# A change to a kernel

A Trainium2 kernel in raw Bass. Each change is traced through the code before it is run; then its result is given, and at the end why.

## The inputs

From the reference program:

~~~python
D_MODEL = 1024
BATCH = 1
SEQ = 1024
DEPTH = 1
CTX_LEN = 256
GRID_W = 64
NORM_EPS = 1e-6
ROPE_BASE = 10000.0
Q_BLOCK = 128
GDN_HEADS = 4
GDN_DK = 128
GDN_DV = 128
GDN_CHUNK = 64
CONV_W = 5
GDN_WIDTH = GDN_HEADS * GDN_DV
GDN_QK = GDN_HEADS * GDN_DK
GDN_CONV_CH = 2 * GDN_QK + GDN_WIDTH
GDN_COLS = GDN_CONV_CH + GDN_WIDTH + 4 * GDN_HEADS
MLA_HEADS = 4
MLA_Q_RANK = 256
MLA_KV_RANK = 128
MLA_NOPE = 64
MLA_ROPE = 32
MLA_V = 64
MLA_WIDTH = MLA_HEADS * MLA_V
MLA_COLS = MLA_Q_RANK + MLA_KV_RANK + MLA_ROPE + MLA_WIDTH
MLA_SCALE = (MLA_NOPE + MLA_ROPE) ** -0.5
DIFF_HEADS = 4
DIFF_QK = 32
DIFF_V = 64
DIFF_WIDTH = DIFF_HEADS * DIFF_V
DIFF_QK_COLS = DIFF_HEADS * 2 * DIFF_QK
DIFF_COLS = 2 * DIFF_QK_COLS + 2 * DIFF_WIDTH
DIFF_SCALE = DIFF_QK ** -0.5
MIX_WIDTH = GDN_WIDTH + MLA_WIDTH + DIFF_WIDTH
IN_COLS = GDN_COLS + MLA_COLS + DIFF_COLS
kernel_name = 'hybrid_parallel_groups_dit_block'
_drawn_inputs = setup_inputs
def setup_inputs(seed: int = 0) -> dict:
    key = jax.random.key(seed)
    ks = jax.random.split(key, 20)
    L = DEPTH
    def nrm(k, shape, s):
        return jax.random.normal(k, shape, jnp.float32) * s
    dt = jnp.exp(jax.random.uniform(ks[11], (L, 2, GDN_HEADS), jnp.float32,
                                    minval=math.log(1e-3), maxval=math.log(1e-1)))
    return {
        'x': nrm(ks[0], (BATCH, SEQ, D_MODEL), 1.0),
        'c': nrm(ks[1], (BATCH, D_MODEL), 1.0),
        'ctx': nrm(ks[2], (BATCH, CTX_LEN, D_MODEL), 1.0),
        'c_ctx': nrm(ks[3], (D_MODEL,), 1.0),
        'ada_w': nrm(ks[4], (L, D_MODEL, 3 * D_MODEL), 0.5 * D_MODEL ** -0.5),
        'ada_b': nrm(ks[5], (L, 3 * D_MODEL), 0.01),
        'pre_gain': 1.0 + nrm(ks[6], (L, D_MODEL), 0.02),
        'post_gain': 1.0 + nrm(ks[7], (L, D_MODEL), 0.02),
        'w_in': nrm(ks[8], (L, D_MODEL, IN_COLS), D_MODEL ** -0.5),
        'gdn_conv': nrm(ks[9], (L, CONV_W, GDN_CONV_CH), CONV_W ** -0.5),
        'gdn_a_log': jnp.log(jax.random.uniform(ks[10], (L, 2, GDN_HEADS), jnp.float32, minval=1.0, maxval=16.0)),
        'gdn_dt_bias': dt + jnp.log(-jnp.expm1(-dt)),
        'gdn_out_gain': 1.0 + nrm(ks[12], (L, GDN_DV), 0.02),
        'mla_q_gain': 1.0 + nrm(ks[13], (L, MLA_Q_RANK), 0.02),
        'mla_w_uq': nrm(ks[14], (L, MLA_Q_RANK, MLA_HEADS * (MLA_NOPE + MLA_ROPE)), MLA_Q_RANK ** -0.5),
        'mla_kv_gain': 1.0 + nrm(ks[15], (L, MLA_KV_RANK), 0.02),
        'mla_w_ukv': nrm(ks[16], (L, MLA_KV_RANK, MLA_HEADS * (MLA_NOPE + MLA_V)), MLA_KV_RANK ** -0.5),
        'diff_lambda': nrm(ks[17], (L, 4, DIFF_QK), 0.1),
        'diff_sub_gain': 1.0 + nrm(ks[18], (L, DIFF_V), 0.02),
        'w_out': nrm(ks[19], (L, MIX_WIDTH, D_MODEL), MIX_WIDTH ** -0.5),
    }
def setup_inputs(seed=0):
    import zlib
    import numpy as np
    out = dict(_drawn_inputs(seed))
    spreads = {}
    factors = {'ada_b': 4.635,
     'pre_gain': 6.936,
     'post_gain': 8.0,
     'gdn_out_gain': 8.0,
     'mla_q_gain': 8.0,
     'mla_w_uq': 3.785,
     'mla_kv_gain': 8.0,
     'diff_lambda': 8.0,
     'diff_sub_gain': 8.0}
    for name, (base, spread) in spreads.items():
        noise = np.random.default_rng([zlib.crc32(name.encode()), seed]).standard_normal(out[name].shape)
        drawn = base * np.exp(spread * noise) if base else spread * noise
        out[name] = __import__('jax').numpy.asarray(drawn.astype(out[name].dtype))
    for name, factor in factors.items():
        out[name] = (out[name] * factor).astype(out[name].dtype)
    return out
~~~

## The kernel

This version passes the check below. Parts that the changes do not touch are left out, as marked.

~~~python
import math
from contextlib import ExitStack
import numpy as np
import concourse.bass as bass
from concourse import mybir
F32 = mybir.dt.float32
ALU = mybir.AluOpType
ACT = mybir.ActivationFunctionType
AX = mybir.AxisListType
P = 128
D = 1024
KD = D // P
LAT, CTX = 1024, 256
TOK = LAT + CTX
NT = TOK // P
NLAT = LAT // P
SEG = 512
H = 4
# ... lines 19 to 24 left out
MLA_NOPE, MLA_ROPE, MLA_V = 64, 32, 64
MLA_QK = MLA_NOPE + MLA_ROPE
# ... lines 27 to 51 left out
def hybrid_block(nc, x, ctx_in, cols_d, const_d, rope_d, ada_w, w_in, w_uq, w_ukv, w_out, out):
    es = ExitStack()
    with es:
# ... lines 55 to 58 left out
        def need(eng, s, n):
            if n > 0:
                eng.wait_ge(s, n)
        ps = es.enter_context(nc.psum_tensor("ps", [P, 8, SEG], F32))
# ... lines 63 to 87 left out
        ident, ones = cst("ident"), cst("ones")
# ... lines 89 to 143 left out
        S = view(20, 2, H * P)
# ... lines 145 to 158 left out
        dk = view(98, 2, TOK)
# ... lines 160 to 167 left out
        QTm = view(0, H, LAT)
        KTm = view(16, H, TOK)
        V_tok = view(148, NT, H * MLA_V)
        cq_sq = view(118, 2, LAT)
        kv_sq = view(126, TOK)
        cq_rn = view(118, LAT)
        kv_rn = view(126, TOK)
        kr_buf = view(122, LAT)
        prob = view(118, 4, TOK)
        wT = view(138, 2, TOK)
        o_tok = view(158, 2, 2 * H * 64)
        d_sq = view(162, H, 64)
        dqz = [view(36, 2 * H, P), view(85, 2 * H, P)]
        NSET = NLAT * 3 * H
        stat = sb("stat", [P, 2 * NSET + 4 * NLAT * 2 * H + 2 * NLAT * H + 16])
        nmax = stat[:, 0:NSET]
# ... lines 184 to 205 left out
        n_sq n_exp n_done mq_mm mq_ev mq_swap mq_t mq_c mq_done mk_mm mk_ev mk_rope mv_mm mv_ev kr_c kr_done
        qz_done sc_mm mx_done p_exp l_inv w_done wt_mm wt_ev_a wt_ev_d pv_mm pv_ev d_sqd d_red d_ln d_exp d_norm ot_mm mix_b
        wo_in y_mm y_sq y_ln y_exp y_scaled x2_in0 x2_in1 y_out0 y_out1 y_added""".split()
        sm = {n: sem(n) for n in names}
# ... lines 210 to 219 left out
        def ntok(kind):
            return LAT if kind in LAT_ONLY else TOK
        def aux_jobs():
            jobs = []
            for i in range(NG + 3):
# ... lines 225 to 230 left out
                if 0 <= t < NG and GDN_TILES[t] == "misc":
                    jobs.append(("logits", t, 0, TOK, i))
                if 0 <= t < NG and GDN_TILES[t] in "kv":
                    for s, w in segments(TOK):
# ... lines 235 to 237 left out
        def aux_at(i, what):
            return [(j, a) for j, a in enumerate(AUX) if a[4] == i and a[0] in what]
# ... lines 240 to 248 left out
        for j in range(len(REST_TILES) + 1):
            if j >= 1:
                kind = REST_TILES[j - 1]
                if kind in ("za", "dq", "dk"):
                    for s, w in segments(LAT):
                        AUX2.append((kind, j - 1, s, w, j))
                if kind == "dv":
                    for s, w in segments(TOK):
                        AUX2.append((kind, j - 1, s, w, j))
                if j == NORM_AT:
                    AUX2 += [("sum_q", -1, s, w, j) for s, w in segments(LAT)]
                    AUX2 += [("sum_kv", -1, s, w, j) for s, w in segments(TOK)]
# ... lines 261 to 268 left out
        ROPED = [j for j, k in enumerate(REST_TILES) if k in ("dq", "dk")]
        ZT = [j for j, k in enumerate(REST_TILES) if k[0] == "z" or k == "dz"]
        CT = [j for j, k in enumerate(REST_TILES) if j not in ZT]
        order = [[8, 9] + list(range(8)), [9, 8] + list(range(7, -1, -1))]
        LATSTEP = [[m for m in range(20) if order[m % 2][m // 2] < NLAT]][0]
        UNITS = [(qb, u) for qb in range(NLAT) for i in range(H) for u in (i, H + i)]
        def sets_of(n):
            qb, u = UNITS[n]
# ... lines 277 to 282 stand in the diff
            sp.dma_start(cols[:, :], cols_d).then_inc(sm["cols_in"], 16)
            sp.dma_start(const[:, :, :], const_d).then_inc(sm["const_in"], 16)
            sp.dma_start(ada[0], ada_w[0]).then_inc(ada_in[0], 16)
            sp.dma_start(ada[1], ada_w[1]).then_inc(ada_in[1], 16)
            for gi, (t0, n) in enumerate(GROUPS):
                for t in range(t0, t0 + n):
                    sp.dma_start(xin[:, t, :], xv[t] if t < NLAT else cv_d[t - NLAT]).then_inc(x_in[gi], 16)
# ... lines 290 to 298 left out
            sp.dma_start(hT_spill, arena[:, 0:KD * TOK]).then_inc(sm["spill"], 16)
# ... lines 300 to 304 left out
            half = KD // 2 * TOK
# ... lines 306 to 320 left out
            sp.wait_ge(sm["mq_done"], H)
# ... lines 322 to 326 left out
            for t in range(NLAT):
                if t == 0:
                    sp.wait_ge(sm["wt_mm"], 3 * len(UNITS))
# ... lines 330 to 339 left out
        def wait_aux(pe, j):
            strict = "gates" in (AUX[j][0], AUX[j - 1][0], AUX[j - 2][0])
            need(pe, sm["aux_read"], j if strict else j - 1)
        def turn_x(pe, gi):
            t0, n = GROUPS[gi]
            for k in range(KD):
                q = gi * KD + k
# ... lines 347 to 351 left out
                for t in range(n):
                    last = nc.tensor.transpose(ps[:, 4 + q % 4, t * P:(t + 1) * P],
                                               xin[:, t0 + t, k * P:(k + 1) * P], ident)
                last.then_inc(sm["xT_mm"], 1)
        def project(pe, i, n, free_sem, free_n, done, parity=None, late_half=None):
            parity = i % 2 if parity is None else parity
            pe.wait_ge(w_in_s[i % W_RING], 16 * (i // W_RING + 1))
            if free_sem is not None:
                need(pe, free_sem, free_n)
            for s, w in segments(n):
                for k in range(KD):
                    if late_half is not None and s == 0 and k == KD // 2:
                        pe.wait_ge(late_half, 16)
                    last = nc.tensor.matmul(ps[:, 3 * parity + s // SEG, 0:w], w_ring[:, i % W_RING, k, :],
                                            hT[:, k, s:s + w], start=(k == 0), stop=(k == KD - 1))
            last.then_inc(done, 1)
        def swap_q(pe, h):
# ... lines 369 to 372 left out
            need(pe, sm["mq_t"], h)
            for s, w in segments(LAT):
                last = nc.tensor.matmul(ps[KR0:KR0 + 32, 6 + s // SEG, 0:w],
                                        cst("swap")[KR0:KR0 + 32, KR0:KR0 + 32],
                                        QTm[KR0:KR0 + 32, h, s:s + w], start=True, stop=True)
            last.then_inc(sm["mq_swap"], 1)
        @block.tensor
        def _(pe):
            mm, tr = nc.tensor.matmul, nc.tensor.transpose
            pe.wait_ge(sm["c_silu"], 1)
            def modulate(piece):
                pe.wait_ge(ada_in[piece], 16)
                need(pe, sm["row_read"], piece)
                b = 6 if piece == 2 else 0
                for k in range(KD):
                    for i in range(2):
                        last = mm(ps[64 * i:64 * i + 2, b + i, :], cs[:, 2 * k:2 * k + 2],
                                  ada[piece][:, k, i * SEG:(i + 1) * SEG], start=(k == 0), stop=(k == KD - 1))
# ... lines 391 to 503 left out
            for i in range(NT):
                for d in range(2):
# ... lines 506 to 510 left out
                    need(pe, sm["s_upd"], m - 1)
                    lat_before = len([q for q in LATSTEP if q <= m - 2])
                    need(pe, sm["o1_done"], lat_before)
                    for h in range(H):
                        last = mm(ps[:, 4 * d, h * P:(h + 1) * P], kT[:, h, cc], S[:, d, h * P:(h + 1) * P],
                                  start=True, stop=True)
                    last.then_inc(sm["ks_mm"], 1)
                    if c < NLAT:
                        need(pe, sm["t2_done"], lat_before)
                        for h in range(H):
                            last = mm(ps[:, 4 * d + 3, h * P:(h + 1) * P], qT[:, h, cc], S[:, d, h * P:(h + 1) * P],
                                      start=True, stop=True)
                        last.then_inc(sm["qs_mm"], 1)
                for d in range(2):
# ... lines 525 to 527 left out
                    for h in range(H):
                        last = mm(ps[:, 4 * d + 1, h * P:(h + 1) * P], Um[:, d, h * P:(h + 1) * P],
                                  R[:, d, h * P:(h + 1) * P], start=True, stop=True)
                    last.then_inc(sm["tr4_mm"], 1)
                for d in range(2):
# ... lines 533 to 535 left out
                    for h in range(H):
                        last = mm(ps[:, 4 * d + 2, h * P:(h + 1) * P], k_tok[:, c, h * P:(h + 1) * P],
                                  Vs[:, d, h * P:(h + 1) * P], start=True, stop=True)
                    last.then_inc(sm["ds_mm"], 1)
                    if c < NLAT:
                        for h in range(H):
                            last = mm(ps[:, 4 * d, h * P:(h + 1) * P], QK[:, d * NLAT + c, h * P:(h + 1) * P],
# ... lines 543 to 545 left out
            for j in range(NR + 1):
# ... lines 547 to 557 left out
                for a, (kind, t, s, w, jj) in enumerate(AUX2):
# ... lines 559 to 562 left out
                    if kind == "za":
                        pe.wait_ge(sm["o_ready"], 1)
                        h = t - first_of["za"]
                        for c in range(w // P):
                            cc = s // P + c
                            last = tr(ps[:, bank, c * P:(c + 1) * P], o_acc[:, cc, h * P:(h + 1) * P], ident)
                    elif kind == "sum_q":
                        pe.wait_ge(sm["n_sq"], 3)
                        for k in range(2):
                            last = mm(ps[:, bank, 0:w], ones, cq_sq[:, k, s:s + w], start=(k == 0), stop=(k == 1))
                    elif kind == "sum_kv":
                        last = mm(ps[:, bank, 0:w], ones, kv_sq[:, s:s + w], start=True, stop=True)
                    elif kind == "swap_kr":
                        pe.wait_ge(sm["kr_back"], 16)
                        last = mm(ps[KR0:KR0 + 32, bank, 0:w], cst("swap")[KR0:KR0 + 32, KR0:KR0 + 32],
                                  krT[KR0:KR0 + 32, s:s + w], start=True, stop=True)
                    else:
                        pe.wait_ge(sm["c_evac"], CT.index(t) + 1)
                        if kind == "dv":
                            for c in range(w // P):
                                last = tr(ps[:, bank, c * P:(c + 1) * P], dvT[:, s + c * P:s + (c + 1) * P], ident)
                        else:
                            src = (dq if kind == "dq" else dk)[:, t - first_of[kind], :]
                            last = mm(ps[:, bank, 0:w], cst("swap"), src[:, s:s + w], start=True, stop=True)
# ... lines 587 to 590 left out
            for h in range(H):
                b = 2 * (h % 2)
                need(pe, sm["mq_ev"], h - 1)
                for s, w in segments(LAT):
                    for k in range(2):
                        last = mm(ps[0:MLA_QK, b + s // SEG, 0:w], uq_sb[:, k, h * MLA_QK:(h + 1) * MLA_QK],
# ... lines 597 to 600 left out
            for v in range(NT // 2):
# ... lines 602 to 605 left out
                for e in range(2):
                    c = 2 * v + e
                    last = mm(ps[:, v % 2, 256 * e:256 * e + 256], ckv[:, c * P:(c + 1) * P],
                              ukv_sb.rearrange("p (h a) -> p h a", h=H)[:, :, MLA_NOPE:], start=True, stop=True)
                last.then_inc(sm["mv_mm"], 1)
            swap_q(pe, H - 1)
            for h in range(H):
                if h == 0:
                    pe.wait_ge(sm["mv_ev"], NT // 2)
                need(pe, sm["mk_ev"], h - 1)
                b = 3 * (h % 2)
                for s, w in segments(TOK):
# ... lines 618 to 645 stand in the diff
                s, w = KSEG[gi]
                if gi == 0:
                    if u < H:
                        pe.wait_ge(sm["p_exp"], sets_of(n)[0] + 1)
                    else:
                        pe.wait_ge(sm["w_done"], qb * H + u - H + 1)
# ... lines 652 to 698 stand in the diff
                    pe.wait_ge(sm["wo_in"], 16 * KD)
                    pe.wait_ge(sm["mix_b"], 2 * NLAT)
                    pe.wait_ge(sm["p_exp"], NSET)
                b = 2 * (t % 2)
                need(pe, sm["y_scaled"], t - 1)
                for i in range(2):
                    for k in range(KD):
                        last = mm(ps[:, b + i, :], mixT[:, k, t * P:(t + 1) * P], wo_sb[k][:, i * SEG:(i + 1) * SEG],
# ... lines 707 to 709 left out
        def _(act):
# ... lines 711 to 714 left out
            def x_stat(gi):
                t0, n = GROUPS[gi]
                act.wait_ge(x_in[gi], 16 * n)
                for t in range(t0, t0 + n):
                    need(act, sm["ssq_done"], t)
# ... lines 720 to 723 left out
                act.wait_ge(sm["rs_done"], 2 * gi + 1)
                A(r, r, ACT.Exp, scale=-0.5).then_inc(sm["rs_done"], 1)
            def rows_out(piece):
                act.wait_ge(sm["ada_mm"], piece + 1)
                need(act, sm["mod_turn"], piece)
                b = 6 if piece == 2 else 0
                A(mod_row[0:2, 0:SEG], ps[0:2, b, :], ACT.Copy)
                A(mod_row[64:66, SEG:D], ps[64:66, b + 1, :], ACT.Copy).then_inc(sm["row_read"], 1)
            rows_out(0)
            for gi, (t0, n) in enumerate(GROUPS):
                x_stat(gi)
                if gi == 0:
                    rows_out(1)
                for k in range(1, KD, 2):
                    q = gi * KD + k
# ... lines 739 to 744 left out
            def turned_out(i):
                for j, (what, t, s, w, _) in aux_at(i, ("turn", "logits")):
                    act.wait_ge(sm["aux_mm"], j + 1)
                    bank = 6 + j % 2
                    if what == "logits":
                        A(gates[:, 0:16 * NT], ps[:, bank, 0:16 * NT], ACT.Copy).then_inc(sm["aux_read"], 1)
# ... lines 751 to 753 left out
                    A(dst[:, s // P:(s + w) // P, h * P:(h + 1) * P],
                      ps[:, bank, 0:w].rearrange("p (c n) -> p c n", n=P), ACT.Copy,
# ... lines 756 to 769 left out
            for i in range(NG + 3):
# ... lines 771 to 774 left out
                if i < NG:
                    act.wait_ge(sm["in_mm"], i + 1)
                    b = 3 * (i % 2)
                    if i == 0:
                        A(misc[:, 0:LAT], ps[:, b:b + 2, :], ACT.Copy)
                        A(misc[:, LAT:TOK], ps[:, b + 2, 0:CTX], ACT.Copy).then_inc(sm["evac_done"], 1)
                    else:
                        if i < 3:
                            act.wait_ge(sm["pad_done"], 6)
                        need(act, sm["conv_step"], 5 * (i - 2))
                        op = A(raw[i % 2][:, 2:2 + LAT], ps[:, b:b + 2, :], ACT.Copy)
                        if GDN_TILES[i] != "q":
                            op = A(raw[i % 2][:, CTX_RAW:CTX_RAW + CTX], ps[:, b + 2, 0:CTX], ACT.Copy)
# ... lines 788 to 790 left out
                if i == 3:
                    act.wait_ge(sm["gp_mm"], 1)
                    A(GP[:, :], ps[:, 6:8, :], ACT.Copy).then_inc(sm["GP_done"], 1)
                t = i - 1
                if 1 <= t < NG:
                    n = LAT if GDN_TILES[t] == "q" else CV_W
                    act.wait_ge(sm["conv_step"], 5 * t)
                    need(act, sm["silu_done"], t - 1)
# ... lines 799 to 811 left out
            for g, group in enumerate(INVERSES):
                for s, c in enumerate(group):
# ... lines 814 to 822 left out
                    A(iv[s]["gbc"], g_[:, c, :].unsqueeze(2).broadcast_to([P, 8, P]), ACT.Copy
                      ).then_inc(sm["gbc_done"], 1)
                for s, c in enumerate(group):
                    act.wait_ge(sm["ex_done"], 8 * (c + 1))
                    A(iv[s]["E"], iv[s]["E"], ACT.Exp).then_inc(sm["e_done"], 1)
                for s, c in enumerate(group):
                    act.wait_ge(sm["tr_mm"], c + 1)
                    act.wait_ge(sm["qk_done"], 2 * min(c + 1, NLAT))
                    A(iv[s]["P"], ps[:, 2 * s, :], ACT.Copy).then_inc(sm["p_done"], 1)
            for m in LATSTEP:
# ... lines 833 to 835 left out
                need(act, sm["oa_done"], len([q for q in LATSTEP if q <= m - 2]))
                for h in range(H):
                    op = A(t2[:, d, h * P:(h + 1) * P], ps[:, 4 * d + 3, h * P:(h + 1) * P], ACT.Copy,
# ... lines 839 to 845 left out
            for j, kind in enumerate(REST_TILES):
# ... lines 847 to 849 left out
                if j in ZT:
                    z = ZT.index(j)
                    need(act, sm["z_done"], z - 1)
# ... lines 853 to 857 left out
                if kind == "dv":
                    need(act, sm["aux2_mm"], len([a for a in AUX2 if a[4] <= j]) if i else 0)
                dst = {"cq": lambda: cq[:, i, :], "ckv": lambda: ckv, "dq": lambda: dq[:, i, :],
                       "dk": lambda: dk[:, i, :], "dv": lambda: dvT}[kind]()
                op = A(dst[:, 0:LAT], ps[:, b:b + 2, :], ACT.Copy, scale=DIFF_SCALE if kind == "dq" else 1.0)
                if kind not in LAT_ONLY:
                    op = A(dst[:, LAT:TOK], ps[:, b + 2, 0:CTX], ACT.Copy)
                op.then_inc(sm["c_evac"], 1)
                if j == NORM_AT:
                    sums = [(a, e) for a, e in enumerate(AUX2) if by_act(e)]
# ... lines 868 to 877 left out
            for h in range(H):
                act.wait_ge(sm["mq_mm"], h + 1)
                b = 2 * (h % 2)
                A(QTm[0:MLA_QK, h, :], ps[0:MLA_QK, b:b + 2, :], ACT.Copy, scale=MLA_SCALE).then_inc(sm["mq_ev"], 1)
            for v in range(NT // 2):
                act.wait_ge(sm["mv_mm"], v + 1)
                A(V_tok[:, 2 * v:2 * v + 2, :], ps[:, v % 2, :].rearrange("p (a b) -> p a b", a=2),
                  ACT.Copy).then_inc(sm["mv_ev"], 1)
            for h in range(H):
                act.wait_ge(sm["mk_mm"], h + 1)
                b = 3 * (h % 2)
                A(KTm[0:MLA_NOPE, h, 0:LAT], ps[0:MLA_NOPE, b:b + 2, :], ACT.Copy)
                A(KTm[0:MLA_NOPE, h, LAT:TOK], ps[0:MLA_NOPE, b + 2, 0:CTX], ACT.Copy).then_inc(sm["mk_ev"], 1)
                if h == 0:
                    act.wait_ge(sm["kr_done"], 1)
                A(KTm[KR0:MLA_QK, h, :], krT[KR0:MLA_QK, :], ACT.Copy).then_inc(sm["mk_rope"], 1)
            def exps(st):
                act.wait_ge(sm["mx_done"], st + 1)
                if st >= 4:
                    prev = [q for q in range(len(UNITS)) if st - 4 in sets_of(q)][0]
                    act.wait_ge(sm["wt_mm"], 3 * (prev + 1))
                if st < 4:
                    act.wait_ge(sm["n_done"], 3)
                b = 3 * (st % 2)
                A(prob[:, st % 4, :], ps[:, b:b + 3, :].rearrange("p a b -> p (a b)")[:, 0:TOK], ACT.Exp,
                  bias=nmax[:, st:st + 1], accum_out=lsum[:, st:st + 1]).then_inc(sm["p_exp"], 1)
            def turned(n, gi):
                s, w = KSEG[gi]
# ... lines 906 to 912 stand in the diff
                  bias=eps_col).then_inc(sm["d_ln"], 1)
# ... lines 914 to 929 stand in the diff
                b = 2 * (t % 2)
                need(act, sm["y_sq"], t)
                A(y_junk, ps[:, b:b + 2, :], ACT.Square, accum_out=yst[:, t:t + 1]).then_inc(sm["y_sq"], 1)
                act.wait_ge(sm["y_sq"], t + 1)
                r = yst[:, NLAT + t:NLAT + t + 1]
                A(r, yst[:, t:t + 1], ACT.Ln, scale=1.0 / D, bias=eps_col).then_inc(sm["y_ln"], 1)
# ... lines 936 to 938 left out
        def _(dve):
# ... lines 940 to 950 left out
            def xn(gi):
                t0, n = GROUPS[gi]
                for t in range(t0, t0 + n):
                    dve.wait_ge(sm["rs_done"], 2 * gi + 2)
                    V.tensor_scalar(xin[:, t, :], xin[:, t, :], rstd[:, t:t + 1], None,
                                    ALU.mult).then_inc(sm["xn_done"], 1)
            def hT_even(gi):
                t0, n = GROUPS[gi]
                m = 0 if t0 < NLAT else 1
                for k in range(0, KD, 2):
                    q = gi * KD + k
# ... lines 962 to 989 left out
            def gate_row():
# ... lines 991 to 993 left out
                V.tensor_tensor(gp_diag, ident.unsqueeze(1).broadcast_to([P, KD, P]),
                                gp_col.unsqueeze(2).broadcast_to([P, KD, P]), ALU.mult).then_inc(sm["diag_done"], 1)
            def gates_d0():
                logits_read = [j for j, a in enumerate(AUX) if a[0] == "logits"][0] + 1
                dve.wait_ge(sm["aux_read"], logits_read)
                V.tensor_tensor(xa, lg[:, :, 8:16], col("dt", 0, 8).unsqueeze(1).broadcast_to([P, NT, 8]),
# ... lines 1000 to 1007 left out
                V.scalar_tensor_tensor(out=g_, in0=sp, scalar=-1.0, in1=ea[:, :].unsqueeze(1).broadcast_to([P, NT, 8]),
                                       op0=ALU.mult, op1=ALU.mult).then_inc(sm["gt_d"], 1)
            def gates_d1():
                gj = [j for j, a in enumerate(AUX) if a[0] == "gates"][0]
                gb = 6 + gj % 2
                dve.wait_ge(sm["aux_mm"], gj + 1)
                V.tensor_copy(gam, ps[:, gb, 0:8 * NT].rearrange("p (c n) -> p c n", n=8)).then_inc(sm["gt_d"], 1)
                V.tensor_copy(tot, ps[:, gb, 128:128 + 8 * NT].rearrange("p (c n) -> p c n", n=8)).then_inc(sm["gt_d"], 1)
# ... lines 1016 to 1024 left out
            for i in range(NG + 1):
# ... lines 1026 to 1029 left out
                if 1 <= i < NG:
                    n = LAT if GDN_TILES[i] == "q" else CV_W
                    dve.wait_ge(sm["evac_done"], i + 1)
                    need(dve, sm["silu_done"], i - 2)
# ... lines 1034 to 1044 left out
                if 1 <= t < NG:
# ... lines 1046 to 1048 left out
                    if GDN_TILES[t] == "v" and t >= 2 and GDN_TILES[t - 2] == "v":
                        dve.wait_ge(sm["aux_mm"], max(j for j, a in enumerate(AUX) if a[1] == t - 2) + 1)
# ... lines 1051 to 1058 left out
            for g, group in enumerate(INVERSES):
# ... lines 1060 to 1067 left out
                for s, c in enumerate(group):
# ... lines 1069 to 1077 left out
                    V.tensor_tensor(Qc, heads(ident), Qc, ALU.subtract).then_inc(sm["q_step"], 1)
# ... lines 1079 to 1086 left out
                        V.tensor_tensor(iv[s]["X"], ps[:, 2 * s, :].rearrange("p (h n) -> p h n", n=P),
                                        heads(cst(f"sib{LEVELS[lev + 1]}")), ALU.mult).then_inc(sm["xs_done"], 1)
# ... lines 1089 to 1092 left out
                            V.tensor_tensor(iv[s]["P"], iv[s]["P"],
                                            ps[:, 2 * s, :].rearrange("p (h n) -> p h n", n=P),
                                            ALU.subtract).then_inc(sm["upd"], 1)
# ... lines 1096 to 1101 left out
            for i in range(NT):
# ... lines 1103 to 1110 left out
                for d in range(2):
# ... lines 1112 to 1116 left out
                    need(dve, sm["qkv_mm"], len([q for q in LATSTEP if q <= m - 2]))
# ... lines 1118 to 1131 left out
            V.tensor_reduce(o_stat[:, 0:NLAT * H], o_sq, AX.X, ALU.add).then_inc(sm["ostat_d"], 1)
# ... lines 1133 to 1140 left out
            V.tensor_reduce(lamt[:, 0:2], lp, AX.X, ALU.add).then_inc(sm["lam_d"], 1)
# ... lines 1142 to 1145 left out
            def latent_norms():
# ... lines 1147 to 1152 left out
                wait_read2(dve, max(a for a, e in enumerate(AUX2) if e[0] == "swap_kr"))
# ... lines 1154 to 1162 left out
            for j in range(len(REST_TILES) + 1):
                if j == NORM_AT + 1:
                    latent_norms()
                if j < len(REST_TILES) and j in ZT:
# ... lines 1167 to 1169 left out
                    wait_read2(dve, max([a for a, e in enumerate(AUX2) if e[0] == "za" and e[1] <= j - 2] or [-1]))
# ... lines 1171 to 1173 left out
                for a, (kind, t, s, w, jj) in enumerate(AUX2):
# ... lines 1175 to 1188 left out
                    elif kind == "dv":
# ... lines 1190 to 1193 left out
                    else:
                        dve.wait_ge(sm["rope_in"], 16)
                        r = ROPED.index(t)
                        if s == 0:
                            need(dve, sm["rope_done"], 2 * r)
# ... lines 1199 to 1201 left out
            for h in range(H):
                dve.wait_ge(sm["mq_swap"], h + 1)
                dve.wait_ge(sm["mq_done"], h) if h else dve.wait_ge(sm["kr_done"], 1)
                V.tensor_tensor(rbuf[rows, :].rearrange("p (a b) -> p a b", a=2), ps[rows, 6:8, :],
                                rope[rows, 1, :].rearrange("p (a b) -> p a b", a=2), ALU.mult).then_inc(sm["mq_t"], 1)
                V.tensor_tensor(QTm[rows, h, :], QTm[rows, h, :], rope[rows, 0, :], ALU.mult).then_inc(sm["mq_c"], 1)
                dve.wait_ge(sm["mq_t"], h + 1)
                dve.wait_ge(sm["mq_c"], h + 1)
                V.tensor_tensor(QTm[rows, h, :], QTm[rows, h, :], rbuf[rows, :], ALU.add).then_inc(sm["mq_done"], 1)
            dve.wait_ge(sm["lam_a"], 1)
            V.tensor_tensor(lamt[:, 5:6], lamt[:, 1:2], lamt[:, 0:1], ALU.subtract).then_inc(sm["lam_d"], 1)
# ... lines 1213 to 1224 stand in the diff
                op.then_inc(sm["l_inv"], 1)
                return linv[0]
            def combine(n):
                qb, u = UNITS[n]
                st = sets_of(n)
                dve.wait_ge(sm["p_exp"], st[-1] + 1)
                v = counted(V.reciprocal(rinv[:, n:n + 1], lsum[:, st[0]:st[0] + 1]))
                if u < H:
                    return
                v = counted(V.reciprocal(rinv1[:, n:n + 1], lsum[:, st[1]:st[1] + 1]))
                dve.wait_ge(sm["l_inv"], v)
                v = counted(V.scalar_tensor_tensor(out=coef[:, n:n + 1], in0=lsum[:, st[0]:st[0] + 1],
                                                   scalar=lamt[:, 6:7], in1=rinv1[:, n:n + 1],
                                                   op0=ALU.mult, op1=ALU.mult))
                dve.wait_ge(sm["l_inv"], v)
                p0, p1 = prob[:, st[0] % 4, :], prob[:, st[1] % 4, :]
                V.scalar_tensor_tensor(out=p0, in0=p1, scalar=coef[:, n:n + 1], in1=p0, op0=ALU.mult,
                                       op1=ALU.add).then_inc(sm["w_done"], 1)
            def turned(n):
                s, w = KSEG[2]
                dve.wait_ge(sm["wt_mm"], 3 * n + 3)
                need(dve, sm["pv_mm"], n - 1)
                V.tensor_copy(wT[:, n % 2, s:s + w], ps[:, 6, 0:w]).then_inc(sm["wt_ev_d"], 1)
            def out_part(n):
# ... lines 1249 to 1255 stand in the diff
            def square(qb):
                dve.wait_ge(sm["pv_ev"], 8 * (qb + 1))
                V.tensor_tensor(d_sq, diff_out(qb), diff_out(qb), ALU.mult).then_inc(sm["d_sqd"], 1)
                dve.wait_ge(sm["d_sqd"], qb + 1)
                V.tensor_reduce(dss[:, 4 * qb:4 * qb + 4], d_sq, AX.X, ALU.add).then_inc(sm["d_red"], 1)
            def normalise(qb):
                dve.wait_ge(sm["d_exp"], qb + 1)
                V.tensor_tensor(diff_out(qb), diff_out(qb),
                                drs[:, 4 * qb:4 * qb + 4].unsqueeze(2).broadcast_to([P, H, 64]),
                                ALU.mult).then_inc(sm["d_norm"], 1)
            def mix(qb):
                dve.wait_ge(sm["ot_mm"], qb + 1)
                mx = mixT[:, :, qb * P:(qb + 1) * P]
                pso = ps[:, 6, :].rearrange("p (i n) -> p i n", n=P)
                V.scalar_tensor_tensor(out=mx[:, 4:6, :], in0=pso[:, 0:2, :], scalar=0.5,
# ... lines 1271 to 1293 stand in the diff
                dve.wait_ge(sm["y_exp"], t + 1)
                if t >= 2:
                    dve.wait_ge(y_out[t % 2], 16 * (t // 2))
                if t == 0:
                    dve.wait_ge(sm["wt_mm"], 3 * len(UNITS))
                b = 2 * (t % 2)
# ... lines 1300 to 1304 left out
        def _(pool):
# ... lines 1306 to 1311 left out
            for i in range(NG + 3):
                t = i - 1
                if 1 <= t < NG:
                    y = y_of(t)
                    if GDN_TILES[t] in "qk":
                        n = ntok(GDN_TILES[t])
                        pool.wait_ge(sm["silu_done"], t)
                        need(pool, sm["fin_done"], QKI.index(t) - 1)
# ... lines 1320 to 1326 left out
            for g, group in enumerate(INVERSES):
                for s, c in enumerate(group):
# ... lines 1329 to 1336 left out
                for lev in range(6):
                    for s, c in enumerate(group):
# ... lines 1339 to 1356 left out
            for i in range(NT + 1):
                for d in range(2):
                    m = 2 * i + d
                    if i < NT:
                        c = order[d][i]
                        need(pool, sm["tr4_mm"], m - 1)
                        G.tensor_tensor(h3(Um[:, d, :]), h3(Q_all[:, c, :]), heads(cst("triu" if d == 0 else "tril")),
                                        ALU.mult).then_inc(sm["um_done"], 1)
                        need(pool, sm["s_upd"], m - 1)
                        G.tensor_tensor(h3(Sg[:, d, :]), h3(S[:, d, :]), per_head(GL[:, c, 4 * d:4 * d + 4]),
                                        ALU.mult).then_inc(sm["sg_done"], 1)
                    if m - 2 in LATSTEP:
# ... lines 1369 to 1371 left out
                        need(pool, sm["oa_done"], li)
# ... lines 1373 to 1378 left out
            for j, kind in enumerate(REST_TILES + [""]):
# ... lines 1380 to 1384 left out
                if j - 1 in ROPED:
# ... lines 1386 to 1388 left out
                    a = max(q for q, e in enumerate(AUX2) if e[1] == t)
                    dst = (dq if kind == "dq" else dk)[:, t - first_of[kind], 0:LAT]
# ... lines 1391 to 1396 left out
            for qb in range(NLAT):
# ... lines 1398 to 1400 left out
                if qb == 1:
                    pool.wait_ge(sm["mk_rope"], H)
                if qb >= 2:
                    pool.wait_ge(sm["sc_mm"], 3 * H * (qb - 1))
                for i in range(2):
                    G.tensor_tensor(dqz[qb % 2][:, 4 * i:4 * i + 4, :],
                                    dq[:, i, qb * P:(qb + 1) * P].unsqueeze(1).broadcast_to([P, 4, P]),
                                    col("quad", 0, 4).unsqueeze(2).broadcast_to([P, 4, P]),
                                    ALU.mult).then_inc(sm["qz_done"], 1)
# ... lines 1410 to 1480 left out
~~~

## The check

Each version is built for the chip and then run in the instruction-level simulator with its race detector on. The run must end, and the outputs must be finite and agree with the reference within bounds. A version can fail by a data race, a semaphore race, a deadlock, NaN or inf, wrong values, a read of memory that it has not written, or a refusal by the build. The simulator fills memory that was never written with NaN and refuses most reads of bytes that still belong to an earlier tile.

## Change 1, to the kernel above

~~~diff
--- before.py
+++ after.py
@@ -277,6 +277,8 @@
             st = 3 * (qb * H + u % H)
             return [st] if u < H else [st + 1, st + 2]
         KSEG = segments(TOK)
+        NU = len(UNITS)
+        PAIRS = NU // 2
         block = es.enter_context(nc.Block())
         @block.sync
         def _(sp):
@@ -618,28 +620,28 @@
                     last = mm(ps[0:MLA_NOPE, b + s // SEG, 0:w], ukv_sb[:, h * P:h * P + MLA_NOPE],
                               ckv[:, s:s + w], start=True, stop=True)
                 last.then_inc(sm["mk_mm"], 1)
-            def scores(n):
+            def scores(st):
+                n, e = (2 * (st // 3), 0) if st % 3 == 0 else (2 * (st // 3) + 1, st % 3 - 1)
                 qb, u = UNITS[n]
                 qc = slice(qb * P, (qb + 1) * P)
-                for e, st in enumerate(sets_of(n)):
-                    if st >= 2:
-                        pe.wait_ge(sm["p_exp"], st - 1)
-                    if st < 2:
-                        pe.wait_ge(sm["mk_ev"], H)
-                        pe.wait_ge(sm["mk_rope"], H)
-                        pe.wait_ge(sm["mq_done"], H)
-                    if e == 0 and u == H:
-                        pe.wait_ge(sm["qz_done"], 2 * (qb + 1))
-                    b = 3 * (st % 2)
-                    for s, w in KSEG:
-                        if u < H:
-                            last = mm(ps[:, b + s // SEG, 0:w], QTm[0:MLA_QK, u, qc], KTm[0:MLA_QK, u, s:s + w],
-                                      start=True, stop=True)
-                        else:
-                            g = 2 * (u - H) + e
-                            last = mm(ps[:, b + s // SEG, 0:w], dqz[qb % 2][:, g, :], dk[:, g // 4, s:s + w],
-                                      start=True, stop=True)
-                    last.then_inc(sm["sc_mm"], 1)
+                if st >= 2:
+                    pe.wait_ge(sm["p_exp"], st - 1)
+                if st < 2:
+                    pe.wait_ge(sm["mk_ev"], H)
+                    pe.wait_ge(sm["mk_rope"], H)
+                    pe.wait_ge(sm["mq_done"], H)
+                if e == 0 and u == H:
+                    pe.wait_ge(sm["qz_done"], 2 * (qb + 1))
+                b = 3 * (st % 2)
+                for s, w in KSEG:
+                    if u < H:
+                        last = mm(ps[:, b + s // SEG, 0:w], QTm[0:MLA_QK, u, qc], KTm[0:MLA_QK, u, s:s + w],
+                                  start=True, stop=True)
+                    else:
+                        g = 2 * (u - H) + e
+                        last = mm(ps[:, b + s // SEG, 0:w], dqz[qb % 2][:, g, :], dk[:, g // 4, s:s + w],
+                                  start=True, stop=True)
+                last.then_inc(sm["sc_mm"], 1)
             def turn_probs(n, gi):
                 qb, u = UNITS[n]
                 slot = sets_of(n)[0] % 4
@@ -652,47 +654,57 @@
                     if n == 0:
                         pe.wait_ge(sm["mq_t"], H)
                     need(pe, sm["wt_ev_d"], n)
-                    if n % 8 == 3 and n > 8:
+                    if n >= 13 and n % 8 == 5:
                         pe.wait_ge(sm["mix_b"], 2 * (n // 8))
+                elif gi == 1:
+                    need(pe, sm["pv_ev"], n - 1)
                 else:
-                    pe.wait_ge(sm["wt_ev_a"], 2 * n + gi)
+                    pe.wait_ge(sm["wt_ev_a"], 2 * n + 1)
                 for c in range(w // P):
-                    last = tr(ps[:, 6, c * P:(c + 1) * P], prob[:, slot, s + c * P:s + (c + 1) * P], ident)
+                    last = tr(ps[:, 7 if gi == 1 else 6, c * P:(c + 1) * P], prob[:, slot, s + c * P:s + (c + 1) * P],
+                              ident)
                 last.then_inc(sm["wt_mm"], 1)
-            def pv(n, gi):
+            def pv(n):
                 qb, u = UNITS[n]
-                s, w = KSEG[gi]
-                if gi == 0:
-                    need(pe, sm["pv_ev"], n)
-                if gi < 2:
-                    pe.wait_ge(sm["wt_ev_a"], 2 * n + gi + 1)
-                else:
-                    pe.wait_ge(sm["wt_ev_d"], n + 1)
+                pe.wait_ge(sm["wt_ev_a"], 2 * min(n + 2, NU))
+                pe.wait_ge(sm["wt_ev_d"], n + 1)
+                if n == NU - 1:
+                    pe.wait_ge(sm["pv_ev"], n)
                 V = V_tok if u < H else dv_tok
                 h = u % H
-                for c in range(s // P, (s + w) // P):
-                    last = mm(ps[:, 7, u * 64:u * 64 + 64], wT[:, n % 2, c * P:(c + 1) * P],
+                for c in range(NT):
+                    last = mm(ps[:, 7, 0:64], wT[:, n % 2, c * P:(c + 1) * P],
                               V[:, c, h * 64:h * 64 + 64], start=(c == 0), stop=(c == NT - 1))
-                if gi == 2:
-                    last.then_inc(sm["pv_mm"], 1)
+                last.then_inc(sm["pv_mm"], 1)
             def turn_out(qb, n):
                 pe.wait_ge(sm["d_norm"], qb + 1)
                 pe.wait_ge(sm["wt_ev_d"], n)
                 for i in range(4):
                     last = tr(ps[:, 6, i * P:(i + 1) * P], o_tok[:, qb % 2, i * P:(i + 1) * P], ident)
                 last.then_inc(sm["ot_mm"], 1)
-            NU = len(UNITS)
             scores(0)
-            for n in range(NU + 1):
-                if n + 1 < NU:
-                    scores(n + 1)
-                for gi in range(len(KSEG)):
-                    if n < NU:
-                        turn_probs(n, gi)
-                    if n >= 1:
-                        pv(n - 1, gi)
-                if n >= 8 and n % 8 == 2:
-                    turn_out(n // 8 - 1, n + 1)
+            for i in range(PAIRS + 1):
+                if i < PAIRS:
+                    scores(3 * i + 1)
+                if i >= 1:
+                    turn_probs(2 * i - 1, 0)
+                    turn_probs(2 * i - 1, 1)
+                if i < PAIRS:
+                    scores(3 * i + 2)
+                if i >= 1:
+                    turn_probs(2 * i - 1, 2)
+                    pv(2 * i - 2)
+                if i < PAIRS:
+                    turn_probs(2 * i, 0)
+                    turn_probs(2 * i, 1)
+                if i + 1 < PAIRS:
+                    scores(3 * i + 3)
+                if i < PAIRS:
+                    turn_probs(2 * i, 2)
+                if i >= 1:
+                    pv(2 * i - 1)
+                if i >= 6 and i % H == 2:
+                    turn_out(i // H - 1, 2 * i + 1)
             turn_out(NLAT - 1, NU)
             for t in range(NLAT):
                 if t == 0:
@@ -906,7 +918,7 @@
                 act.wait_ge(sm["wt_mm"], 3 * n + gi + 1)
                 if gi == 0:
                     need(act, sm["pv_mm"], n - 1)
-                A(wT[:, n % 2, s:s + w], ps[:, 6, 0:w], ACT.Copy).then_inc(sm["wt_ev_a"], 1)
+                A(wT[:, n % 2, s:s + w], ps[:, 6 + gi, 0:w], ACT.Copy).then_inc(sm["wt_ev_a"], 1)
             def d_stat(qb):
                 act.wait_ge(sm["d_red"], qb + 1)
                 A(drs[:, 4 * qb:4 * qb + 4], dss[:, 4 * qb:4 * qb + 4], ACT.Ln, scale=1.0 / DIFF_V,
@@ -914,16 +926,20 @@
                 act.wait_ge(sm["d_ln"], qb + 1)
                 A(drs[:, 4 * qb:4 * qb + 4], drs[:, 4 * qb:4 * qb + 4], ACT.Exp, scale=-0.5).then_inc(sm["d_exp"], 1)
             exps(0)
-            for n in range(len(UNITS)):
-                if n >= 8 and n % 8 == 1:
-                    d_stat(n // 8 - 1)
-                coming = sets_of(n + 1) if n + 1 < len(UNITS) else []
-                if len(coming) == 2:
-                    exps(coming[0])
-                turned(n, 0)
-                turned(n, 1)
-                if coming:
-                    exps(coming[-1])
+            for i in range(PAIRS + 1):
+                if i >= 1:
+                    turned(2 * i - 1, 0)
+                    turned(2 * i - 1, 1)
+                if i < PAIRS:
+                    exps(3 * i + 1)
+                if i >= 5 and i % H == 1:
+                    d_stat(i // H - 1)
+                if i < PAIRS:
+                    exps(3 * i + 2)
+                    turned(2 * i, 0)
+                    turned(2 * i, 1)
+                if i + 1 < PAIRS:
+                    exps(3 * i + 3)
             d_stat(NLAT - 1)
             for t in range(NLAT):
                 act.wait_ge(sm["y_mm"], t + 1)
@@ -1213,12 +1229,11 @@
             dve.wait_ge(sm["lam_d"], 5)
             V.tensor_scalar(lamt[:, 6:7], lamt[:, 5:6], -LAM_INIT, None, ALU.add).then_inc(sm["lam_d"], 1)
             dve.wait_ge(sm["lam_d"], 6)
-            def row_max(n):
-                for st in sets_of(n):
-                    dve.wait_ge(sm["sc_mm"], st + 1)
-                    b = 3 * (st % 2)
-                    V.tensor_reduce(nmax[:, st:st + 1], ps[:, b:b + 3, :].rearrange("p a b -> p (a b)")[:, 0:TOK],
-                                    AX.X, ALU.max, negate=True).then_inc(sm["mx_done"], 1)
+            def row_max(st):
+                dve.wait_ge(sm["sc_mm"], st + 1)
+                b = 3 * (st % 2)
+                V.tensor_reduce(nmax[:, st:st + 1], ps[:, b:b + 3, :].rearrange("p a b -> p (a b)")[:, 0:TOK],
+                                AX.X, ALU.max, negate=True).then_inc(sm["mx_done"], 1)
             linv = [0]
             def counted(op):
                 linv[0] += 1
@@ -1249,7 +1264,7 @@
                 qb, u = UNITS[n]
                 dve.wait_ge(sm["pv_mm"], n + 1)
                 dve.wait_ge(sm["l_inv"], linv[0])
-                V.tensor_scalar(o_tok[:, qb % 2, u * 64:u * 64 + 64], ps[:, 7, u * 64:u * 64 + 64],
+                V.tensor_scalar(o_tok[:, qb % 2, u * 64:u * 64 + 64], ps[:, 7, 0:64],
                                 rinv[:, n:n + 1], None, ALU.mult).then_inc(sm["pv_ev"], 1)
             def diff_out(qb):
                 return o_tok[:, qb % 2, H * 64:].rearrange("p (h n) -> p h n", n=64)
@@ -1271,23 +1286,29 @@
                                        in1=mx[:, 4:6, :], op0=ALU.mult, op1=ALU.mult).then_inc(sm["mix_b"], 1)
                 V.scalar_tensor_tensor(out=mx[:, 6:8, :], in0=pso[:, 2:4, :], scalar=lamt[:, 4:5],
                                        in1=mx[:, 6:8, :], op0=ALU.mult, op1=ALU.mult).then_inc(sm["mix_b"], 1)
-            NU = len(UNITS)
             row_max(0)
-            for n in range(NU + 1):
-                if n < NU:
-                    combine(n)
-                if n > 8 and n % 8 == 3:
-                    mix(n // 8 - 1)
-                if n + 1 < NU:
-                    row_max(n + 1)
-                if n < NU:
-                    turned(n)
-                if n >= 1:
-                    out_part(n - 1)
-                if n >= 8 and n % 8 == 0:
-                    square(n // 8 - 1)
-                if n >= 8 and n % 8 == 1:
-                    normalise(n // 8 - 1)
+            for i in range(PAIRS + 1):
+                if i >= 7 and i % H == 3:
+                    mix(i // H - 1)
+                if i < PAIRS:
+                    row_max(3 * i + 1)
+                    row_max(3 * i + 2)
+                if i >= 1:
+                    turned(2 * i - 1)
+                    out_part(2 * i - 2)
+                if i + 1 < PAIRS:
+                    row_max(3 * i + 3)
+                if i < PAIRS:
+                    turned(2 * i)
+                if i >= 1:
+                    out_part(2 * i - 1)
+                if i >= 4 and i % H == 0:
+                    square(i // H - 1)
+                if i >= 5 and i % H == 1:
+                    normalise(i // H - 1)
+                if i < PAIRS:
+                    combine(2 * i)
+                    combine(2 * i + 1)
             normalise(NLAT - 1)
             mix(NLAT - 1)
             for t in range(NLAT):
~~~

### Trace

1. The diff, hunk by hunk.
- Names: `NU = 64`, `PAIRS = 32`, moved up.
- `scores(st)`: one score set per call, banks 3*(st%2) onward, `sc_mm`, `p_exp`.
- `turn_probs`: gi 1 goes to bank 7 and waits `pv_ev >= n-1`; gi 2 waits `wt_ev_a >= 2n+1`; the `mix_b` wait moves to n%8==5.
- `pv(n)`: whole unit into bank 7 columns 0:64; new waits.
- PE loop over pairs.
- ACT `turned` reads bank 6+gi; ACT loop over pairs.
- DVE `row_max(st)`, `out_part` reading `ps[:, 7, 0:64]`, DVE loop over pairs.

2. Set numbering. `UNITS` alternates u<H (even n) and u>=H (odd n). Unit 2i holds set 3i, and unit 2i+1 holds 3i+1 and 3i+2. `scores` maps st=0 to n=0, 1 to (1,0), 2 to (1,1), and 95 to (63,1). All 96 sets are issued in order: trip i gives 3i+1, 3i+2, 3i+3. ACT and DVE use the same order.

3. Score banks. `scores(st)` waits `p_exp >= st-1`, so exps(st-2), and row_max(st-2) before it, have finished with banks 3*(st%2). `qz_done` is awaited at the first diff set of each block. Sound.

4. Prob slots. exps(3i+1) reuses the slot of set 3i-3, unit 2i-2, and waits `wt_mm >= 6i-3`. exps(3i+2) waits `wt_mm >= 6i`, which turn_probs(2i-1,2) supplies. PE issues that after scores(3i+2), which needs only `p_exp >= 3i+1`. Those transposes followed `w_done`, so combine's reads are finished as well.

5. Does any engine order deadlock? For a middle trip i:
- turn(2i-1,0) needs `w_done` from combine(2i-1), at the end of DVE trip i-1.
- turn(2i-1,1) needs `pv_ev >= 2i-2`, from out_part(2i-3) in trip i-1.
- pv(2i-2) needs `wt_ev_a >= 4i`, from turned(2i-1,1), early in ACT trip i.
- turn(2i,0) needs `wt_ev_d >= 2i`, from DVE turned(2i-1), which waits `wt_mm >= 6i`, already issued.
- turn(2i,1) needs `pv_ev >= 2i-1`, from out_part(2i-2), which DVE places before row_max(3i+3).
- scores(3i+3) needs `p_exp >= 3i+2`, from exps(3i+1).
- pv(2i-1) needs `wt_ev_a >= 4i+2`, from turned(2i,1), whose own `pv_mm >= 2i-1` is pv(2i-2).
No cycle. In the last trip, 32, pv(62) waits `wt_ev_a >= 128`, and pv(63) waits 128 and `pv_ev >= 63`. All are reachable.

6. Block tail. square(0) at i=4 waits `pv_ev >= 8`, given by out_part(7) in that trip. d_stat(0) and normalise(0) come at i=5, turn_out(0,13) at i=6, mix(0) at i=7. The next bank 6 write is turn(13,0), where n%8==5 gives `mix_b >= 2`. Last: turn_out(6,61) at i=30, then turn(61,0) waits `mix_b >= 14`. square(7) falls at i=32. `o_tok` slot 0 is rewritten by out_part(16) at i=9, after mix(0) waited on `ot_mm`. Closed.

7. Bank 6. turn(n,0) waits `wt_ev_d >= n`, so DVE's read of unit n-1 is over. turn(n,2) waits `wt_ev_a >= 2n+1`, so turned(n,0) is over. Both hold for every n.

8. Bank 7 has two readers: ACT turned(n,1) and DVE out_part(n). Against DVE: turn(n,1) follows pv(n-2) and waits `pv_ev >= n-1`, which covers it; pv(n) follows turn(n+1,1) and inherits `pv_ev >= n`; pv(63) waits explicitly. Columns 0:64 are shared safely, since a whole accumulation group is issued without interruption and starts with `start=(c == 0)`.

9. Bank 7 against ACT. Before turn(n,1), what proves turned(n-1,1) has read the bank? The wait `need(pe, sm["pv_ev"], n - 1)` does not name ACT. For n>=2, PE issued pv(n-2) earlier, whose `wt_ev_a >= 2*min(n, NU)` covers unit n-1. Example n=2: pv(0) waits 4, so turned(1,1) is done. That closes n from 2 to 63.

10. For n=1 no pv has been issued. PE sequence: scores(0), scores(1), scores(2), turn(0,0), turn(0,1), scores(3), turn(0,2), scores(4), turn(1,0), turn(1,1). Waits after turn(0,1):
- scores(3): `p_exp >= 2`.
- turn(0,2): `wt_ev_a >= 1`, which is turned(0,0) only.
- scores(4): `p_exp >= 3`, exps(2), which ACT issues before turned(0,0).
- turn(1,0): `w_done >= 1` and `wt_ev_d >= 1`.
- turn(1,1): `need` with n-1 = 0 emits nothing.

11. Could `w_done` or `wt_ev_d` carry the order indirectly? DVE turned(0) waits `wt_mm >= 3`, which carries only `wt_ev_a >= 1`. combine(1) waits `p_exp >= 3` and `l_inv`. row_max(3) waits `sc_mm >= 4`. ACT's trip 0 is exps(1), exps(2), turned(0,0), turned(0,1), exps(3). `p_exp = 4` would cover turned(0,1), but the first wait for it is scores(5), after turn(1,1). Nothing brings `wt_ev_a = 2` to PE.

12. Hence the transposes of turn_probs(1,1) write bank 7, all 512 columns, while ACT's turned(0,1) read of the same 512 columns is unordered with them. The Trainium skill's PSUM page says a TensorE write and a ScalarE read on one bank and quadrant must be guarded by a semaphore. The old code was safe: both went through bank 6, with `wt_ev_a >= 2n+gi` before gi 2. In likely timing the read ends first, because combine(1) runs over 1280 columns before `w_done`, so values would probably stay right; only a race check based on ordering sees it.

13. First use of bank 7: turn(0,0) waits `mq_t >= H`, so the swap results in banks 6 and 7 have been read. wT slots: turned on both engines waits `pv_mm >= n-1`. `out_part` finds its `rinv` from combine in the previous trip and waits `l_inv`. These are sound.

14. Weighing: numerics, progress and the steady state hold. One hole remains, at the start of the pipeline: the PE write to bank 7 for unit 1 against the ACT read for unit 0. The forecast is a data race on that bank; the doubt is whether the detector judges by ordering or by actual overlap.

Verdict before the run: it fails with a data race (chance of passing: 21 in 100).

### Result

The version failed with a data race.

~~~text
PsumBankConflict: PSUM bank conflict (core 0): PE WRITE(ps) and the earlier Activation READ(ps) both use PSUM bank 7, partitions 0-31, and nothing orders them: the earlier instruction is Activation instruction #282 and engine PE is only synchronized with Activation instructions through #281.
Prior Instruction I-5816 : ACT Activation wait:S[wt_mm]>=2 out=[dt.float32@arena_set+35840:[[47104, 128], [1, 512]]] in=[dt.float32@ps_set+3584:[[4096, 128], [1, 512]], 0, 1, 0] func=ActivationFunctionType.Copy  update:S[wt_ev_a]++1
Current Instruction I-3025 :  PE Matmult out=[dt.float32@ps_set+3584:[[4096, 128], [1, 128]]] in=[dt.float32@const_set:[[2560, 128], [1, 128]], dt.float32@arena_set+32000:[[47104, 128], [1, 128]]] start_tensor_calc=True stop_tensor_calc=True is_transpose=True tile_size=(128, 128) tile_position=(0, 0) 
~~~

## Trying a fix

Steps 10 to 12 found it. The Activation read waiting for `wt_mm` >= 2 is `turned(0, 1)` on bank 7, and the PE write is a transpose of `turn_probs(1, 1)`. PE knows Activation only through #281, not #282. The gi 1 branch must wait for `wt_ev_a` >= 2n.

~~~diff
--- before.py
+++ after.py
@@ -658,4 +658,5 @@
                         pe.wait_ge(sm["mix_b"], 2 * (n // 8))
                 elif gi == 1:
+                    need(pe, sm["wt_ev_a"], 2 * n)
                     need(pe, sm["pv_ev"], n - 1)
                 else:
~~~

For n = 1 the new wait asks for `wt_ev_a` >= 2, which `turned(0, 1)` supplies after needing only `wt_mm` >= 2, already issued by PE. For n = 0 nothing is emitted, and from n = 2 the count is already implied by `pv(n - 2)`, so no deadlock is added. Other bank 7 pairs, including ACT reads against DVE reads, are ordered through PE. The remaining risk is a fault in a left-out line or later in the run. Chance of passing: 90 in 100.

The patched version passed the check.

The run confirms that the missing order was the only fault this check reports; the patched version was not run on a chip. The patch cures it. The wait stands in the code for every n from 1 on, but it adds an order only at n = 1, between `turned(0, 1)` and `turn_probs(1, 1)`, the pair in the message. By the code, raising the gi 2 wait to 2n+2 would also order that pair, but it would hold `turn_probs(n, 2)` behind `turned(n, 1)` for every unit; that form was not run.

## Why change 1 failed

The rule that decides is that two engines on one PSUM bank and quadrant need an order between them, whichever bytes they touch. It stands in the check's message and in the Trainium skill's PSUM page. Before the change, these loops gave bank 7 only PE writes and DVE reads, so `pv_ev` was enough there, and ACT's reads went to bank 6 under `wt_ev_a`. By that page a true overlap would raise `PSUM_COLLISION` and corrupt data on a chip. Whether they would overlap there is not run; the transpose first waits for combine(1), which makes overlap less likely.

The trace in hindsight. The forecast was right. Steps 9 to 12 decided it: they found the `wt_ev_a` cover for n from 2 to 63, listed the PE waits from turn(0,1) to turn(1,1), and named the pair that the check reported. One detail in step 5 is false: "turned(2i,1), whose own `pv_mm >= 2i-1`". That wait is under `if gi == 0`, so it belongs to turned(2i,0), which ACT issues just before; the deadlock argument is unchanged. The result settles the doubt left in step 14: the check reports a missing order, citing what PE is "only synchronized with". It does not settle step 12's guess that the read would finish first on a chip. The trace named no second fault, and the patched version showed none.

To carry over. When a PSUM bank gains a second reader on another engine, check that each new write is ordered after the earlier reads of both, by its own wait or by an inherited one, and that the two readers are ordered against each other. Walk the first trips separately, where a wait inherited from an earlier pipeline stage does not exist yet.
